# A change to a kernel

A Trainium2 kernel in raw Bass. Each change is traced through the code before it is run; then its result is given, and at the end why.

## The inputs

From the reference program:

~~~python
D_MODEL = 1024
BATCH = 1
SEQ = 2048
DEPTH = 1
DEC_BATCH = 8
DEC_SEQ = 8
PAST_LEN = 16384
PAGE_SIZE = 128
N_META = 16
HEAD_DIM = 64
ATT_HEADS = D_MODEL // HEAD_DIM
KV_HEADS = ATT_HEADS // 4
GQA_GROUP = ATT_HEADS // KV_HEADS
ATT_WIDTH = ATT_HEADS * HEAD_DIM
KV_WIDTH = KV_HEADS * HEAD_DIM
WINDOW = 128
ATT_SCALE = HEAD_DIM ** -0.5
ML_HEADS = 4
ML_WIDTH = D_MODEL
ML_DHEAD = ML_WIDTH // ML_HEADS
CHUNK = 128
ROPE_THETA = 10000.0
RMS_EPS = 1e-6
IN_WIDTHS = (ATT_WIDTH, KV_WIDTH, KV_WIDTH, ATT_WIDTH, ML_WIDTH, ML_WIDTH, ML_WIDTH, ML_WIDTH, ML_WIDTH, ML_HEADS, ML_HEADS, D_MODEL, D_MODEL)
N_IN = sum(IN_WIDTHS)
F_GATE_OFF = sum(IN_WIDTHS[:10])
kernel_name = "hybrid_swa_sink_mlstm_gated_merge_step"
_drawn_inputs = setup_inputs
def setup_inputs(seed: int = 0) -> dict:
    key = jax.random.key(seed)
    ks = jax.random.split(key, 20)
    f32 = jnp.float32
    x_prompt = jax.random.normal(ks[0], (BATCH, SEQ, D_MODEL), f32)
    x_sample = jax.random.normal(ks[1], (DEC_BATCH, DEC_SEQ, D_MODEL), f32)
    cache_win_k = jax.random.normal(ks[2], (DEPTH, DEC_BATCH, WINDOW, KV_HEADS, HEAD_DIM), f32)
    cache_win_v = jax.random.normal(ks[3], (DEPTH, DEC_BATCH, WINDOW, KV_HEADS, HEAD_DIM), f32)
    cache_meta_k = jax.random.normal(ks[4], (DEPTH, DEC_BATCH, N_META, KV_HEADS, HEAD_DIM), f32)
    cache_meta_v = jax.random.normal(ks[5], (DEPTH, DEC_BATCH, N_META, KV_HEADS, HEAD_DIM), f32)
    state_C = 0.05 * jax.random.normal(ks[6], (DEPTH, DEC_BATCH, ML_HEADS, ML_DHEAD, ML_DHEAD), f32)
    state_n = 0.1 * jnp.abs(jax.random.normal(ks[7], (DEPTH, DEC_BATCH, ML_HEADS, ML_DHEAD), f32))
    state_m = jax.random.normal(ks[8], (DEPTH, DEC_BATCH, ML_HEADS), f32)
    meta_tokens = jax.random.normal(ks[9], (N_META, D_MODEL), f32)
    g_pre = 1.0 + 0.05 * jax.random.normal(ks[10], (DEPTH, D_MODEL), f32)
    w_in = jax.random.normal(ks[11], (DEPTH, D_MODEL, N_IN), f32) * (D_MODEL ** -0.5)
    b_in = 0.02 * jax.random.normal(ks[12], (DEPTH, N_IN), f32)
    b_in = b_in.at[:, F_GATE_OFF:F_GATE_OFF + ML_HEADS].add(jnp.linspace(3.0, 6.0, ML_HEADS, dtype=f32))
    sinks = 0.5 * jax.random.normal(ks[13], (DEPTH, ATT_HEADS), f32)
    w_pa = jax.random.normal(ks[14], (DEPTH, ATT_WIDTH, D_MODEL), f32) * (ATT_WIDTH ** -0.5)
    w_pb = jax.random.normal(ks[15], (DEPTH, ML_WIDTH, D_MODEL), f32) * (ML_WIDTH ** -0.5)
    w_out = jax.random.normal(ks[16], (DEPTH, D_MODEL, D_MODEL), f32) * (D_MODEL ** -0.5)
    g_post = 1.0 + 0.05 * jax.random.normal(ks[17], (DEPTH, D_MODEL), f32)
    return {"x_prompt": x_prompt, "x_sample": x_sample,
            "cache_win_k": cache_win_k, "cache_win_v": cache_win_v,
            "cache_meta_k": cache_meta_k, "cache_meta_v": cache_meta_v,
            "state_C": state_C, "state_n": state_n, "state_m": state_m,
            "meta_tokens": meta_tokens, "g_pre": g_pre, "w_in": w_in, "b_in": b_in, "sinks": sinks,
            "w_pa": w_pa, "w_pb": w_pb, "w_out": w_out, "g_post": g_post}
def setup_inputs(seed=0):
    import zlib
    import numpy as np
    out = dict(_drawn_inputs(seed))
    spreads = {}
    factors = {'sinks': 8.0}
    for name, (base, spread) in spreads.items():
        noise = np.random.default_rng([zlib.crc32(name.encode()), seed]).standard_normal(out[name].shape)
        drawn = base * np.exp(spread * noise) if base else spread * noise
        out[name] = __import__('jax').numpy.asarray(drawn.astype(out[name].dtype))
    for name, factor in factors.items():
        out[name] = (out[name] * factor).astype(out[name].dtype)
    return out
~~~

## The kernel

This version passes the check below. Parts that the changes do not touch are left out, as marked.

~~~python
from contextlib import ExitStack
import numpy as np
import concourse.bass as bass
from concourse import mybir
F32 = mybir.dt.float32
F32R = mybir.dt.float32r
ACT = mybir.ActivationFunctionType
ALU = mybir.AluOpType
AX_X = mybir.AxisListType.X
P = 128
D = 1024
KT = D // P
# ... lines 13 to 22 left out
HD = 64
# ... lines 24 to 26 left out
MD = 256
# ... lines 28 to 37 left out
C_QM = C_ZA + HEADS * HD
C_KM = C_QM + D
C_VM = C_KM + D
C_OM = C_VM + D
C_ZM = C_OM + D
# ... lines 43 to 46 left out
W_COLS = 5 * MD
STG = 4
def mlstm_chunks(h):
    cols = [c + h * MD + j * P for c in (C_QM, C_KM, C_VM, C_OM, C_ZM) for j in range(MD // P)]
# ... lines 51 to 58 left out
def all_chunks():
    chunks, ml, at = [], [], []
# ... lines 61 to 69 left out
def const_arrays():
# ... lines 71 to 96 left out
    rows = [np.concatenate([mixed, no, no], 1), np.concatenate([meta, no, ok], 1),
# ... lines 98 to 113 left out
        for row in range(P):
# ... lines 115 to 143 left out
def load_chunk(eng, k, c):
# ... lines 145 to 149 left out
    slot = staged(k, c)
    done = k.stage_landed[stage_slot(k, c)]
    if m == "kv":
        for i, cc in enumerate((C_KA, C_VA)):
            src = k.w_in[:, cc + col * HD:cc + (col + 1) * HD].rearrange("(t p) n -> p t n", p=P)
# ... lines 155 to 179 left out
def prelude(nc, k):
    with ExitStack() as ctx:
# ... lines 182 to 185 left out
        def sem(name):
            return k.sem(name)
# ... lines 188 to 222 left out
        rows = sb("rows", [MH * NT, 2, P])
# ... lines 224 to 305 left out
        def _(act):
            def square(t, u, landed):
# ... lines 308 to 312 left out
                nc.scalar.activation(sd[:, u:u + 1], ss[:, u:u + 1], ACT.Sqrt, bias=eps[:, 0:1],
                                     scale=1.0 / D).then_inc(sd_done, 1)
# ... lines 315 to 321 left out
            def gate_rows(t, u):
# ... lines 323 to 325 left out
                nc.scalar.activation(ifrow[:, bass.ds(t, 1), :].rearrange("p a b -> p (a b)"),
                                     p_if[u][0:2 * MH, 0:P], ACT.Identity,
                                     bias=bif[:, 0:1]).then_inc(if_row, 1)
# ... lines 329 to 365 left out
        def _(dve):
            def scale(t, u):
# ... lines 368 to 389 left out
            count = [0]
# ... lines 391 to 501 left out
def load_h(eng, k, n, u, tile, landed_before):
# ... lines 503 to 505 left out
    src = k.h_t[tile] if isinstance(tile, int) else k.h_t[bass.ds(tile, 1)].rearrange("a p j n -> (a p) j n")
# ... lines 507 to 524 left out
def mlstm(nc, k):
    A, B, C = 0, 2 * MD, 4 * MD
    with ExitStack() as ctx:
# ... lines 528 to 531 left out
        def sem(name):
            return k.sem(name)
        bias = sb("ml_bias", [P, 2, W_COLS])
# ... lines 535 to 537 left out
        to = sb("ml_to", [P, MD])
# ... lines 539 to 541 left out
        rows = sb("ml_rows", [P, 2, 2, P])
# ... lines 543 to 565 left out
        tanh_ready, zo_ready, gate_ready = sem("tanh_ready"), sem("zo_ready"), sem("gate_ready")
# ... lines 567 to 575 left out
        c_out, n_tr, n_row = sem("c_out"), sem("n_tr"), sem("n_row")
# ... lines 577 to 582 left out
        def prepared(n):
            unit, part = (n - 1) // 3, (n - 1) % 3
# ... lines 585 to 601 left out
        def _(sp):
# ... lines 603 to 605 left out
            def load_rows(n, u):
                sp.wait_ge(wlog_ready, n - 1)
                src = k.rows_t[n:n + 1] if isinstance(n, int) else k.rows_t[bass.ds(n, 1)]
                sp.dma_start(rows[:, u], src.to_broadcast([P, 2, P])).then_inc(rows_in[u], 16)
            def load_prep(unit):
                s, kt = unit // KH, unit % KH
                for half in range(2):
                    src = k.weights[s][half * LW + kt * P:half * LW + (kt + 1) * P]
# ... lines 614 to 677 left out
        def _(act):
            for c in (8, 9):
                act_split_chunk(nc, k, c)
            def slot(h, t, n, u, half):
# ... lines 682 to 689 left out
                nc.scalar.activation(kw[:, :], qk[:, MD:2 * MD], ACT.Copy,
                                     scale=k.wl_col[:, h, bass.ds(t, 1)]).then_inc(kw_ready, 1)
                if isinstance(t, int) and t == 0:
# ... lines 693 to 695 left out
                    for b in range(NB):
                        nc.scalar.activation(kwz[:, b, :], kw[:, :], ACT.Copy,
                                             scale=k.seqcol[:, 0, b:b + 1]).then_inc(kwz_ready, 1)
# ... lines 699 to 768 left out
        def _(dve):
# ... lines 770 to 792 left out
            def slot(h, t, n, u, half):
# ... lines 794 to 832 left out
                if tile0:
                    if h >= 2:
                        dve.wait_ge(c_out, 16 * (h - 1))
# ... lines 836 to 885 left out
            def splits(h, t, part):
                for block_free, count, c in split_plan(h, t, part):
                    dve.wait_ge(block_free, count)
# ... lines 889 to 893 left out
        def _(pe):
# ... lines 895 to 898 left out
            def proj_ab(h, n, u, bank, col, width, done, free, nchunks):
# ... lines 900 to 905 left out
                project(nc, bank[:, 0:width], k.h_hi[:, u], k.h_lo[:, u], k, col, width).then_inc(done, 1)
# ... lines 907 to 1010 left out
def attention(nc, k):
    BASE = MH * NT
    QC, KC, VC, ZC = 0, GRP * HD, GRP * HD + HD, GRP * HD + 2 * HD
    NK = NMETA + 2 * P
    W = GRP * HD
    with ExitStack() as ctx:
# ... lines 1017 to 1020 left out
        def sem(name):
            return k.sem("at_" + name)
        bias = sb("bias", [P, 2, ZC + W])
# ... lines 1024 to 1089 left out
        waited, early_in = sem("waited"), sem("early_in")
# ... lines 1091 to 1100 left out
        def _(sp):
            def load_bias(a):
                for c, width, at in ((C_QA, W, QC), (C_KA, HD, KC), (C_VA, HD, VC), (C_ZA, W, ZC)):
                    src = k.b_in[0:1, c + a * width:c + (a + 1) * width]
                    sp.dma_start(bias[:, a % 2, at:at + width], src.to_broadcast([P, width])).then_inc(bias_in, 16)
# ... lines 1106 to 1115 left out
            for dst, src in ((kwin, k.cache_win_k), (vwin, k.cache_win_v)):
                sp.dma_start(dst[:, :, :], src[0].rearrange("b w h d -> w b (h d)")).then_inc(cache_in, 16)
            for dst, src in ((kmeta, k.cache_meta_k), (vmeta, k.cache_meta_v)):
                sp.dma_start(dst[:, :], src[0].rearrange("b w h d -> (b w) (h d)")).then_inc(cache_in, 16)
# ... lines 1120 to 1125 left out
            def slot(a, t, m, u, half):
# ... lines 1127 to 1139 left out
                if isinstance(t, int) and t == 0 and a + 1 == KVH:
                    sp.wait_ge(k.w_lo_ready, len(k.chunks))
                    sp.wait_ge(k.w_hi_ready, len(k.chunks))
# ... lines 1143 to 1154 stand in the diff
                        sp.dma_start(om[0, 0, :, a], kvo[0:NMETA, j]).then_inc(kv_out, 16)
                        for b in range(NB):
# ... lines 1157 to 1164 left out
            sp.wait_ge(yt_ready, last_m + 1)
            sp.dma_start(y_dram(KVH - 1, NPT), yt[:, last_m % 2]).then_inc(y_out[last_m % 2], 16)
# ... lines 1167 to 1173 stand in the diff
        def _(pool):
            nc.gpsimd.memset(vs[:, :, :], 0.0).then_inc(setup, 1)
# ... lines 1176 to 1204 left out
        def _(act):
            def slot(a, t, m, u, half):
# ... lines 1207 to 1217 left out
                nc.scalar.activation(zt[:, :], z[:, u], ACT.Tanh, scale=0.5).then_inc(zt_ready, 1)
# ... lines 1219 to 1226 left out
                if not is_first(m, 1):
# ... lines 1228 to 1230 left out
                    nc.scalar.activation(yt[:, 1 - u], p_b[:, W:2 * W].rearrange("p (j c) -> p j c", c=P),
                                         ACT.Copy, scale=0.5).then_inc(yt_ready, 1)
# ... lines 1233 to 1269 left out
            nc.scalar.activation(yt[:, last_m % 2], p_b[:, W:2 * W].rearrange("p (j c) -> p j c", c=P),
                                 ACT.Copy, scale=0.5).then_inc(yt_ready, 1)
        @block.vector
        def _(dve):
            V = nc.vector
            def evict_a(a, m):
# ... lines 1276 to 1279 left out
                V.tensor_tensor(qkv[:, :], p_a[:, 0:ZC], bias[:, a % 2, 0:ZC], ALU.add).then_inc(qkv_ready, 1)
# ... lines 1281 to 1291 left out
            def rotate(a, m, u):
# ... lines 1293 to 1298 left out
                V.tensor_tensor(qr[:, u, 0:n, 1, :], ra[:, :, 1, :], rb[:, :, 0, :], ALU.add).then_inc(rot_ready, 1)
                V.tensor_tensor(qr[:, u, n, 0, :], ra[:, GRP, 0, :], rb[:, GRP, 1, :], ALU.subtract)
                V.tensor_tensor(qr[:, u, n, 1, :], ra[:, GRP, 1, :], rb[:, GRP, 0, :], ALU.add).then_inc(rot_ready, 1)
# ... lines 1302 to 1307 left out
            def evict_z(a, m, u):
                dve.wait_ge(bias_in, 64 * (a + 1))
                dve.wait_ge(proj_b, m + 1)
                V.tensor_tensor(z[:, u], p_b[:, 0:W], bias[:, a % 2, ZC:ZC + W], ALU.add).then_inc(z_ready, 1)
# ... lines 1312 to 1323 left out
            def slot(a, t, m, u, half):
# ... lines 1325 to 1363 left out
                V.tensor_tensor(esl[:, :], nmx[:, :], sink[:, sk:sk + GRP], ALU.add).then_inc(den_step, 1)
# ... lines 1365 to 1371 left out
                V.tensor_tensor(den[:, :], rs[:, :], es[:, :], ALU.add).then_inc(den_step, 1)
# ... lines 1373 to 1403 left out
            def samples(a, m):
# ... lines 1405 to 1411 left out
                for i in range(2):
# ... lines 1413 to 1420 left out
                    V.tensor_tensor(sst[:, i, 3:4], sst[:, i, 1:2], sinks_s[:, 0, a:a + 1], ALU.add).then_inc(smp_dve, 1)
                for i in range(2):
                    dve.wait_ge(smp_act, c0 + 4 + 2 * i)
                    V.tensor_tensor(sst[:, i, 5:6], sst[:, i, 2:3], sst[:, i, 4:5], ALU.add).then_inc(smp_dve, 1)
# ... lines 1425 to 1436 left out
        def _(pe):
            T = nc.tensor
            def ready(a, m, u, free):
# ... lines 1440 to 1518 left out
            def samples(a, m, u):
# ... lines 1520 to 1532 left out
                for i in range(2):
                    rows = qts[:, 4 * i:4 * i + 4, :, :]
# ... lines 1535 to 1547 left out
                for i in range(2):
                    o = (p_t, p_o)[i]
                    cols = slice(i * HD, (i + 1) * HD)
# ... lines 1551 to 1568 left out
LW = 512
KH = KT // 2
NA = 4
N_PASS = 5
GA, PA, GB, PB, OUT = range(N_PASS)
N_ITEM = 1 + NPT // 2
N_PAIR_ITEMS = N_ITEM - 1
N_SINGLE, N_PAIR = 4, 7
N_PROD = N_SINGLE + N_PAIR * N_PAIR_ITEMS
Q_ALL = N_PASS * N_PROD
G_ALL = N_PASS * N_ITEM
# ... lines 1580 to 1585 stand in the diff
R11, R12, R21, R22 = range(4)
RAW_OF = {B11: R11, T1: R11, T2: R11, B21: R21, T3: R12, B22: R22, T4: R21}
SINGLE_SLOT = (T3, B22, B11, B21)
P1, P5, P6, P2, P7, P3, P4 = range(7)
STORING = (GA, PA, GB, OUT)
SCALING = (PA, PB, OUT)
GATING = (GA, GB)
def place(q):
    s, j = q // N_PROD, q % N_PROD
    i = min(j // N_PAIR, N_PAIR_ITEMS)
    return s, i, j - N_PAIR * i
def first_product(g):
    return g // N_ITEM * N_PROD + N_PAIR * (g % N_ITEM)
def is_single(g):
    return g % N_ITEM == N_PAIR_ITEMS
def begins(q):
# ... lines 1602 to 1604 left out
    return G_ALL if q == Q_ALL else None
# ... lines 1606 to 1609 left out
def tile_rows(g):
    return (0,) if is_single(g) else (2 * (g % N_ITEM) + 1, 2 * (g % N_ITEM) + 2)
def row_order(g, row):
    return 2 * (g % N_ITEM) + row
# ... lines 1614 to 1619 stand in the diff
        old = at[-1]
        at.append([old[FORMER[b]] if b in FORMER else spare[(B11, T1).index(b)] for b in range(N_PAIR)])
        spare = [old[B11], old[B21]]
    return at
SLOT_AT = block_slots()
def split_count(q):
    return q - sum(q > p for p in SPLIT_BEFORE)
def last_use(s, slot):
    if slot in SINGLE_SLOT:
        return first_product(N_ITEM * s + N_PAIR_ITEMS) + SINGLE_SLOT.index(slot) + 1
    return first_product(N_ITEM * s + N_PAIR_ITEMS - 1) + slot + 1
def freed_by(s, slot):
    if slot in FORMER:
        return last_use(s - 1, FORMER[slot])
# ... lines 1634 to 1652 stand in the diff
            return ctx.enter_context(nc.sbuf_tensor("tl_" + name, shape, dt))
        def pb(name):
            return ctx.enter_context(nc.psum_tensor("tl_bank_" + name, [P, 512], F32))
        def sem(name):
            return k.sem("tl_" + name)
        w_rest = sb("w", [P, 2, 2, KH, LW], F32R)
        raw = [k.h_raw, sb("raw", [P, 2, KT, P])]
        sums = sb("sums", [P, 4, KH, P])
        t1 = sb("t1", [P, LW])
        u2 = sb("u2", [P, LW])
        p5 = sb("p5", [P, LW])
        p7 = sb("p7", [P, LW])
        c = sb("c", [P, 2, D])
        e = sb("e", [P, 4, D])
        bias = sb("bias", [P, D + LW])
        small = sb("small", [P, 8])
        eps, ss, sd, rstd = small[:, 0:1], small[:, 1:3], small[:, 3:5], small[:, 5:7]
# ... lines 1670 to 1675 stand in the diff
        raw_in = [sem("raw_in0"), sem("raw_in1")]
        sums_ready, a_hi, a_lo, prod = sem("sums_ready"), sem("a_hi"), sem("a_lo"), sem("prod")
# ... lines 1678 to 1684 stand in the diff
        merged = [sem("merged0"), sem("merged1")]
        mt_tr, mt_ready, mt_out = sem("mt_tr"), sem("mt_ready"), [sem("mt_out0"), sem("mt_out1")]
# ... lines 1687 to 1689 left out
        def raw_block(g, row, half):
            return raw[g % 2][:, row, half * KH:(half + 1) * KH, :]
        def raw_count(g):
            return 16 * (g // 2 + g % 2)
        def a_part(q, part):
            return k.a_all[:, part, RING[q % NA]]
        def w_row(at, part, t):
            if at < 2:
                return k.w_early[:, at, part, t, :]
            if at < 6:
                return k.w_all[:, at % 2, KH * part + t, (at // 2 - 1) * LW:(at // 2) * LW]
            if at == 6:
                return k.w_all[:, :, KH * part + t, 2 * LW:W_COLS]
            return w_rest[:, at - 7, part, t, :]
        def operand(g, j):
            if is_single(g):
# ... lines 1706 to 1708 left out
        def sum_count(g, j):
            if is_single(g):
                return sums_before(g) + 1 if j == 1 else None
# ... lines 1712 to 1735 stand in the diff
                    sp.wait_ge(mt_out[0], 16 * (row_order(g, n - 1) + 1))
                    sp.wait_ge(mt_out[1], 16 * (row_order(g, n - 1) + 1))
                src = (k.h_t[t:t + n], k.y_t[t:t + n, :, 0:KT], k.h_t[t:t + n], k.y_t[t:t + n, :, KT:2 * KT],
                       k.m_t[t:t + n])[s]
                sp.dma_start(raw[g % 2][:, 0:n], src.rearrange("a p j n -> p a j n")).then_inc(raw_in[g % 2], 16)
            def load_bias(col):
                sp.dma_start(bias[:, 0:D], k.b_in[0:1, col:col + D].to_broadcast([P, D])).then_inc(bias_in, 16)
# ... lines 1743 to 1749 stand in the diff
                    if t == 0:
                        sp.dma_start(e[S0:P, 0], k.x_sample.rearrange("b t d -> (b t) d")).then_inc(e_in[0], 16)
# ... lines 1752 to 1768 stand in the diff
                        sp.dma_start(k.m_t[t, :, j * KH:(j + 1) * KH], mt[:, j * KH:(j + 1) * KH]).then_inc(mt_out[j], 16)
# ... lines 1770 to 1776 stand in the diff
                        sp.dma_start(k.o_y_p[0, (t - 1) * P:t * P], e[:, row]).then_inc(c_out[row], 16)
            def begun(q):
                g = begins(q)
                return g if g is not None and 0 < g < G_ALL else None
# ... lines 1781 to 1783 left out
            load_raw(1)
            load_bias(C_GA)
# ... lines 1786 to 1793 stand in the diff
                    load_raw(g + 1)
                if q == first_product(N_ITEM * PA + 1):
                    sp.wait_ge(c21_ready, N_PAIR_ITEMS)
                    sp.wait_ge(u2b_ready, N_PAIR_ITEMS)
# ... lines 1798 to 1800 left out
                if q == first_product(N_ITEM * OUT) + 2:
                    sp.wait_ge(merged[0], N_ITEM)
                    sp.dma_start(gpost, k.g_post.to_broadcast([P, D])).then_inc(gpost_in, 16)
# ... lines 1804 to 1811 stand in the diff
                g = ended(q - 1, 0)
# ... lines 1813 to 1819 stand in the diff
                    store(g, 1)
                g = begun(q - 2)
                if g is not None and not is_single(g) and (g // N_ITEM in (PA, PB) or g == N_ITEM * OUT):
                    load_e(g, 1)
                g = ended(q - 3, 0)
                if g is not None and g // N_ITEM == OUT:
                    store(g, 0)
                g = ended(q - 4, 0)
                if g is not None and g // N_ITEM == PB:
                    store(g, 0)
                g = begun(q - 4)
                if g is not None and g // N_ITEM == PB and not is_single(g):
                    load_pa(g, 1)
                g = begun(q - 5)
                if g is not None and g > N_ITEM * OUT:
                    load_e(g, 0)
                g = ended(q - 5, 1)
                if g is not None and g // N_ITEM == OUT:
                    store(g, 1)
                g = ended(q - 6, 1)
                if g is not None and g // N_ITEM == PB:
                    store(g, 1)
# ... lines 1842 to 1849 stand in the diff
            def make_sums(g, which):
                n = sums_before(g)
                if g:
                    pool.wait_ge(raw_in[g % 2], raw_count(g))
                if is_single(g):
                    if which == 0:
                        pool.wait_ge(a_lo, split_count(first_product(g - 1) + P5 + 1))
                        G.tensor_tensor(sums[:, 0], raw_block(g, 0, 0), raw_block(g, 0, 1),
                                        ALU.add).then_inc(sums_ready, 1)
                    return
                before, pair_before = first_product(g - 1), g > 0 and not is_single(g - 1)
                if which == 0:
                    if g:
                        pool.wait_ge(a_lo, split_count(before + (P5 if pair_before else 1) + 1))
                    G.tensor_tensor(sums[:, 0], raw_block(g, 1, 0), raw_block(g, 1, 1),
                                    ALU.add).then_inc(sums_ready, 1)
# ... lines 1866 to 1880 left out
            def finish(g, row):
# ... lines 1882 to 1884 left out
                if s == PB:
                    pool.wait_ge(scaled[row], row_uses(SCALING, g, row))
                    pool.wait_ge(e_in[2 + row], 16 * row_uses((PB,), g, row))
                    G.tensor_tensor(c[:, row], c[:, row], e[:, 2 + row], ALU.add).then_inc(merged[row], 1)
                elif s == OUT:
                    pool.wait_ge(normed, row_order(g, row) + 1)
                    pool.wait_ge(e_in[row], 16 * row_uses(SCALING, g, row))
                    G.tensor_tensor(e[:, row], c[:, row], e[:, row], ALU.add).then_inc(scaled[row], 1)
            def make_db(n):
                pool.wait_ge(bias_in, 16 * n)
                G.tensor_tensor(db, bias[:, LW:D], bias[:, 0:LW], ALU.subtract).then_inc(db_ready, 1)
# ... lines 1896 to 1900 left out
            for g in range(G_ALL + 1):
# ... lines 1902 to 1913 left out
                if not is_single(g):
                    pool.wait_ge(u2_ready, m + 1)
                    if s in GATING:
                        G.tensor_tensor(t1[:, :], u2[:, :], db, ALU.add).then_inc(u2b_ready, 1)
                        pool.wait_ge(u2b_ready, m + 1 if s == GA else m + 1 - N_PAIR_ITEMS)
                    pool.wait_ge(p5_ready, m + 1)
                    G.tensor_tensor(p5[:, :], p5[:, :], t1[:, :] if s in GATING else u2[:, :],
                                    ALU.add).then_inc(s5_ready, 1)
                if not is_single(g):
# ... lines 1923 to 1925 left out
                    G.tensor_tensor(c[:, 1, LW:D], p5[:, :], p7[:, :], ALU.add).then_inc(c22_ready, 1)
        @block.scalar
        def _(act):
            A = nc.scalar
            def split_operand(q):
# ... lines 1931 to 1938 left out
                A.activation(a_part(q, 0), operand(g, j), ACT.Copy,
                             scale=-1.0 if negated(g, j) else 1.0).then_inc(a_hi, 1)
            def gate(g, row):
                if row == 0:
                    act.wait_ge(c11_ready, g + 1)
                    act.wait_ge(c12_ready, g + 1)
# ... lines 1945 to 1951 stand in the diff
                    act.wait_ge(c11_ready, g + 1)
                    act.wait_ge(c12_ready, g + 1)
# ... lines 1954 to 1956 left out
                if n == 1:
                    act.wait_ge(merged[1], N_PAIR_ITEMS)
# ... lines 1959 to 1963 left out
                A.activation(junk, c[:, row], ACT.Square, accum_out=ss[:, row:row + 1]).then_inc(ss_ready, 1)
# ... lines 1965 to 1967 left out
                A.activation(sd[:, row:row + 1], ss[:, row:row + 1], ACT.Sqrt, bias=eps,
                             scale=1.0 / D).then_inc(sd_ready, 1)
            def evict_mt(g, row):
                n = row_order(g, row)
                act.wait_ge(mt_tr, n + 1)
                if n == 0:
                    act.wait_ge(c21_ready, pairs_before(N_ITEM * PB))
                    act.wait_ge(c11_ready, N_ITEM * PB)
                    act.wait_ge(c12_ready, N_ITEM * PB)
                    act.wait_ge(u2b_ready, 2 * N_PAIR_ITEMS)
                for j in range(2):
                    if n:
                        act.wait_ge(mt_out[j], 16 * n)
                    A.activation(mt[:, j * KH:(j + 1) * KH, :], bank_t[j][:, :].rearrange("p (j n) -> p j n", n=P),
                                 ACT.Copy, scale=0.5).then_inc(mt_ready, 1)
            split_operand(1)
            split_operand(2)
            for q in range(Q_ALL + 6):
                if 0 < q <= Q_ALL:
# ... lines 1987 to 1992 left out
                    elif j == P1 and s not in GATING:
# ... lines 1994 to 1998 left out
                        A.activation(t1[:, :], bank_x[par][:, :], ACT.Copy).then_inc(t1_ready, 1)
                    elif j == P5:
# ... lines 2001 to 2003 left out
                        A.activation(p5[:, :], bank_z[par][:, :], ACT.Copy).then_inc(p5_ready, 1)
                    elif j == P7:
# ... lines 2006 to 2008 left out
                        A.activation(p7[:, :], bank_y[par][:, :], ACT.Copy).then_inc(p7_ready, 1)
# ... lines 2010 to 2025 left out
        def _(dve):
# ... lines 2027 to 2036 left out
            def scale_row(g, row, cols):
                dve.wait_ge(e_in[row], 16 * row_uses(SCALING, g, row))
                V.scalar_tensor_tensor(out=c[:, row, cols], in0=e[:, row, cols], scalar=1.0, in1=c[:, row, cols],
                                       op0=ALU.add, op1=ALU.mult).then_inc(scaled[row], 1)
            def evict_single(g, j):
                s, par = g // N_ITEM, g % 2
                bank = (bank_x if j == 3 else bank_z)[par]
                ready = c11_ready if j == 3 else c12_ready
                cols = slice(0, LW) if j == 3 else slice(LW, D)
# ... lines 2046 to 2057 stand in the diff
                        dve.wait_ge(c12_ready, g + 1)
                        dve.sem_inc(scaled[0], 1)
            def evict_pair(g, j):
                s, par, m = g // N_ITEM, g % 2, pairs_before(g)
                if j == P1 and s in GATING:
# ... lines 2063 to 2066 left out
                    dve.wait_ge(bias_in, 16 if s == GA else 32)
                    V.tensor_tensor(t1[:, :], bank_x[par][:, :], bias[:, 0:LW], ALU.add).then_inc(t1_ready, 1)
                elif j == P6:
# ... lines 2070 to 2074 left out
                    V.tensor_tensor(u2[:, :], bank_y[par][:, :], t1[:, :], ALU.add).then_inc(u2_ready, 1)
                elif j == P2:
                    c_free(dve, g, 0)
                    if s in GATING:
                        V.tensor_tensor(c[:, 0, 0:LW], bank_x[par][:, :], bias[:, 0:LW], ALU.add).then_inc(c11_ready, 1)
                    elif s == OUT:
                        V.tensor_copy(c[:, 0, 0:LW], bank_x[par][:, :]).then_inc(c11_ready, 1)
                    else:
                        dve.wait_ge(e_in[0], 16 * row_uses(SCALING, g, 0))
                        V.scalar_tensor_tensor(out=c[:, 0, 0:LW], in0=e[:, 0, 0:LW], scalar=1.0, in1=bank_x[par][:, :],
                                               op0=ALU.add, op1=ALU.mult).then_inc(c11_ready, 1)
                elif j == P3:
                    if s in GATING:
                        dve.wait_ge(u2b_ready, m + 1 if s == GA else m + 1 - N_PAIR_ITEMS)
                    V.tensor_tensor(c[:, 0, LW:D], bank_z[par][:, :], t1[:, :] if s in GATING else u2[:, :],
                                    ALU.add).then_inc(c12_ready, 1)
# ... lines 2091 to 2094 left out
                elif j == P4:
                    c_free(dve, g, 1)
                    V.tensor_tensor(c[:, 1, 0:LW], bank_y[par][:, :], u2[:, :], ALU.add).then_inc(c21_ready, 1)
# ... lines 2098 to 2132 left out
        def _(pe):
            T = nc.tensor
            def transposes(g, row):
                pe.wait_ge(merged[row], row_uses((PB,), g, row))
                if row_order(g, row):
                    pe.wait_ge(mt_ready, 2 * row_order(g, row))
                for j in range(KT):
                    last = T.transpose(bank_t[j // KH][:, (j % KH) * P:(j % KH + 1) * P], c[:, row, j * P:(j + 1) * P],
                                       k.ident[:, :])
                last.then_inc(mt_tr, 1)
            def bank_of(bank, at):
                return bank[:, :].rearrange("p (c n) -> p c n", c=2) if at == 6 else bank[:, :]
            def product(q):
                s, i, j = place(q)
                g = N_ITEM * s + i
                par, m = g % 2, pairs_before(g)
                slot = SINGLE_SLOT[j] if is_single(g) else j
# ... lines 2150 to 2155 stand in the diff
                    bank, fresh = (bank_z if j < 2 else bank_x)[par], j in (0, 2)
                    if j == 0:
# ... lines 2158 to 2160 left out
                else:
                    bank = {P1: bank_x, P2: bank_x, P5: bank_z, P3: bank_z, P6: bank_y, P7: bank_y, P4: bank_y}[j][par]
# ... lines 2163 to 2165 left out
                    elif j == P5 and g > 1:
# ... lines 2167 to 2191 left out
def hybrid_layer(nc, k):
    with ExitStack() as ctx:
        def sb(name, shape, dt=F32):
            return ctx.enter_context(nc.sbuf_tensor(name, shape, dt))
        def sem(name):
            return ctx.enter_context(nc.semaphore(name))
        k.sem = sem
        k.chunks, k.ML, k.AT = all_chunks()
        k.landed, slot_total = [], [0] * (2 * STG)
        for c, (m, _, _) in enumerate(k.chunks):
            slot_total[stage_slot(k, c)] += 32 if m == "kv" else 16
            k.landed.append(slot_total[stage_slot(k, c)])
        k.h_t = nc.dram_tensor("h_t", [NT, P, KT, P], F32).ap()
        k.y_t = nc.dram_tensor("y_t", [NT, P, 2 * KT, P], F32).ap()
        k.rows_t = nc.dram_tensor("rows_t", [MH * NT, 2, P], F32).ap()
        k.ga_t = nc.dram_tensor("ga_t", [NT, P, D], F32).ap()
# ... lines 2208 to 2213 stand in the diff
        with nc.sbuf_tensor("stage", [P, STG, KT, P], F32) as k.stage, nc.sbuf_tensor("prep_raw", [P, 4, LW], F32) as k.prep_raw:
            pass
        k.w_early = sb("w_early", [P, 2, 2, KH, LW], F32R)
        k.w_all = sb("w_all", [P, 2, KT, W_COLS], F32R)
        k.w_hi, k.w_lo = k.w_all[:, 0], k.w_all[:, 1]
        k.h_raw = sb("h_raw", [P, 2, KT, P])
        k.a_all = sb("a_all", [P, 2, NA, KH, P], F32R)
# ... lines 2221 to 2258 left out
    k.sem = mixer_sem
# ... lines 2260 to 2265 left out
    k.sem = stage_sem
# ... lines 2267 to 2282 left out
        self.w_in, self.w_pa, self.w_pb, self.w_out = ins["w_in"][0], ins["w_pa"][0], ins["w_pb"][0], ins["w_out"][0]
# ... lines 2284 to 2312 left out
~~~

## The check

Each version is built for the chip and then run in the instruction-level simulator with its race detector on. The run must end, and the outputs must be finite and agree with the reference within bounds. A version can fail by a data race, a semaphore race, a deadlock, NaN or inf, wrong values, a read of memory that it has not written, or a refusal by the build. The simulator fills memory that was never written with NaN and refuses most reads of bytes that still belong to an earlier tile.

## Change 1, to the kernel above

~~~diff
--- before.py
+++ after.py
@@ -1143,12 +1143,14 @@
                     sp.wait_ge(proj_a, m)
                     sp.wait_ge(proj_b, m)
                     for slot in range(4):
-                        load_block(sp, k, 0, slot, None, early_in)
+                        for part in range(2):
+                            load_block(sp, k, 0, slot, part, None, early_in)
                 if is_last(t) and a + 1 == KVH:
                     sp.wait_ge(proj_a, m + 1)
                     sp.wait_ge(proj_b, m + 1)
                     for slot in range(4, N_PAIR):
-                        load_block(sp, k, 0, slot, None, early_in)
+                        for part in range(2):
+                            load_block(sp, k, 0, slot, part, None, k.late_in)
                 if isinstance(t, int) and t == 0:
                     sp.wait_ge(kvo_ready, 4 * a + 2)
                     for j, (om, osm) in enumerate(((k.o_p_mk, k.o_s_wk), (k.o_p_mv, k.o_s_wv))):
@@ -1167,7 +1169,7 @@
             for s in y_out:
                 sp.wait_ge(s, 16 * (last_m + 1) // 2)
             sp.wait_ge(kv_out, 16 * KVH * (2 * NB + 4))
-            sp.wait_ge(early_in, 16 * (N_PAIR + 1))
+            sp.wait_ge(early_in, 32 * 4)
             sp.wait_ge(k.h_lo_ready, (MH + KVH) * NT + 1)
             sp.wait_ge(k.h_in[1], 16 * ((MH + KVH) * NT // 2 + 1))
         @block.gpsimd
@@ -1580,6 +1582,7 @@
 B11, T1, T2, B21, T3, B22, T4 = range(7)
 PREP = (B11, T1, B21, T3, B22, T2, T4)
 FORMER = {T2: T1, B21: T2, T3: T4, B22: T3, T4: B22}
+LOAD_AT = {T2: (-9, -8), B21: (-6, -4), T3: (-3, -2), B22: (-1, 0), T4: (2, 3)}
 N_SLOT = 9
 RING = (0, 2, 3, 1)
 SPLIT_BEFORE = (0, 3)
@@ -1614,6 +1617,8 @@
 def row_uses(passes, g, row):
     s, i = g // N_ITEM, g % N_ITEM
     return (N_ITEM - row) * passes.index(s) + i + 1
+def stores(g):
+    return 16 * (N_PAIR_ITEMS * STORING.index(g // N_ITEM) + g % N_ITEM + 1)
 def block_slots():
     at, spare = [list(range(N_PAIR))], [N_PAIR, N_PAIR + 1]
     for s in range(1, N_PASS):
@@ -1634,19 +1639,22 @@
     return last_use(s - 2, (B11, B21)[(B11, T1).index(slot)]) if s > 1 else None
 def load_count(s, slot):
     at = SLOT_AT[s][slot]
-    return (32 if at == 6 else 16) * sum(SLOT_AT[r].count(at) for r in range(1, s + 1))
-def load_block(eng, k, s, slot, w_rest, landed):
+    return (64 if at == 6 else 32) * sum(SLOT_AT[r].count(at) for r in range(1, s + 1))
+def load_begins(s, slot, part):
+    if slot in FORMER:
+        return first_product(N_ITEM * s) + LOAD_AT[slot][part]
+    return first_product(N_ITEM * (s - 1) + 2) + 2 * (slot == T1) + part
+def load_block(eng, k, s, slot, part, w_rest, landed):
     at = SLOT_AT[s][slot]
-    src = k.w_split[s, slot]
+    src, rows = k.w_split[s, slot, :, part], slice(KH * part, KH * (part + 1))
     if at == 6:
-        for a in range(2):
-            eng.dma_start(k.w_all[:, a, :, 2 * LW:W_COLS].bitcast(F32),
-                          src[:, :, :, a * (LW // 2):(a + 1) * (LW // 2)].rearrange("p a t n -> p (a t) n")).then_inc(landed, 16)
+        for i in range(2):
+            eng.dma_start(k.w_all[:, i, rows, 2 * LW:W_COLS].bitcast(F32),
+                          src[:, :, i * (LW // 2):(i + 1) * (LW // 2)]).then_inc(landed, 16)
     elif 2 <= at < 6:
-        eng.dma_start(k.w_all[:, at % 2, :, (at // 2 - 1) * LW:(at // 2) * LW].bitcast(F32),
-                      src.rearrange("p a t n -> p (a t) n")).then_inc(landed, 16)
+        eng.dma_start(k.w_all[:, at % 2, rows, (at // 2 - 1) * LW:(at // 2) * LW].bitcast(F32), src).then_inc(landed, 16)
     else:
-        eng.dma_start((k.w_early[:, at] if at < 2 else w_rest[:, at - 7]).bitcast(F32), src).then_inc(landed, 16)
+        eng.dma_start((k.w_early[:, at, part] if at < 2 else w_rest[:, at - 7, part]).bitcast(F32), src).then_inc(landed, 16)
 def tail(nc, k):
     with ExitStack() as ctx:
         def sb(name, shape, dt=F32):
@@ -1670,6 +1678,7 @@
         db = bias[:, D:]
         mt = bias[:, 0:D].rearrange("p (j n) -> p j n", n=P)
         gpost, junk = e[:, 2], e[:, 3]
+        c_single = e[:, 2]
         bank_x, bank_y, bank_z = [pb("x0"), pb("x1")], [pb("y0"), pb("y1")], [pb("z0"), pb("z1")]
         bank_t = [pb("t0"), pb("t1")]
         w_in = [sem(f"w_in{i}") for i in range(N_SLOT)]
@@ -1678,7 +1687,7 @@
         t1_ready, u2_ready, u2b_ready = sem("t1_ready"), sem("u2_ready"), sem("u2b_ready")
         p5_ready, p7_ready, s5_ready = sem("p5_ready"), sem("p7_ready"), sem("s5_ready")
         c11_ready, c12_ready, c21_ready, c22_ready = sem("c11"), sem("c12"), sem("c21"), sem("c22")
-        c_out = [sem("c_out0"), sem("c_out1")]
+        c_out, single_out = [sem("c_out0"), sem("c_out1")], sem("single_out")
         e_in = [sem(f"e_in{i}") for i in range(4)]
         scaled = [sem("scaled0"), sem("scaled1")]
         tanh_ready = [sem("tanh0"), sem("tanh1")]
@@ -1712,24 +1721,39 @@
             return sums_before(g) + 1 + (P5, P6, P7, P3).index(j) if j in (P5, P6, P7, P3) else None
         def negated(g, j):
             return is_single(g) and j == 0
+        def c_row(g, row):
+            return c_single if is_single(g) and g // N_ITEM < PB else c[:, row]
+        def wait_stored(eng, g, row):
+            if is_single(g) and g // N_ITEM < PB:
+                eng.wait_ge(single_out, 16 * (STORING.index(g // N_ITEM) + 1))
+            else:
+                eng.wait_ge(c_out[row], stores(g))
+        def stored(g, row):
+            return single_out if is_single(g) and g // N_ITEM < PB else c_out[row]
         def row_before(g, row):
-            return g - 2 if row == 1 and is_single(g - 1) else g - 1
+            if row == 1 or g // N_ITEM <= PB:
+                return g - 2 if is_single(g - 1) else g - 1
+            return g - 1
         def c_free(eng, g, row):
+            if is_single(g) and g // N_ITEM < PB:
+                if g > N_ITEM:
+                    wait_stored(eng, g - N_ITEM, row)
+                return
             h = row_before(g, row)
             if h < 0:
                 return
             if h // N_ITEM == OUT:
                 eng.wait_ge(scaled[row], row_uses(SCALING, h, row))
             elif h // N_ITEM in STORING:
-                eng.wait_ge(c_out[row], 16 * row_uses(STORING, h, row))
+                wait_stored(eng, h, row)
             else:
                 eng.wait_ge(mt_tr, row_order(h, row) + 1)
         @block.sync
         def _(sp):
-            def load_weights(s, slot):
+            def load_weights(s, slot, part):
                 if freed_by(s, slot) is not None:
                     sp.wait_ge(prod, freed_by(s, slot))
-                load_block(sp, k, s, slot, w_rest, w_in[SLOT_AT[s][slot]])
+                load_block(sp, k, s, slot, part, w_rest, w_in[SLOT_AT[s][slot]])
             def load_raw(g):
                 s, t, n = g // N_ITEM, tile_rows(g)[0], len(tile_rows(g))
                 if s == OUT:
@@ -1743,7 +1767,7 @@
             def load_e(g, row):
                 s, t, n = g // N_ITEM, tile_rows(g)[row], row_uses(SCALING, g, row)
                 if s == OUT and g % N_ITEM:
-                    sp.wait_ge(c_out[row], 16 * (row_uses(STORING, g, row) - 1))
+                    wait_stored(sp, g - 1, row)
                 elif n > 1:
                     sp.wait_ge(scaled[row], n - 1)
                 if s == OUT:
@@ -1752,17 +1776,19 @@
                     else:
                         sp.dma_start(e[:, row], k.x_prompt[0, (t - 1) * P:t * P]).then_inc(e_in[row], 16)
                 else:
-                    sp.wait_ge(c_out[row], 16 * row_uses(STORING, g - N_ITEM, row))
+                    wait_stored(sp, g - N_ITEM, row)
                     sp.dma_start(e[:, row], (k.ga_t if s == PA else k.gb_t)[t]).then_inc(e_in[row], 16)
             def load_pa(g, row):
                 if row_uses((PB,), g, row) > 1:
                     sp.wait_ge(merged[row], row_uses((PB,), g, row) - 1)
+                elif row == 0:
+                    wait_stored(sp, N_ITEM * PB - 1, 0)
                 sp.dma_start(e[:, 2 + row], k.pa_t[tile_rows(g)[row]]).then_inc(e_in[2 + row], 16)
             def store(g, row):
                 s, t = g // N_ITEM, tile_rows(g)[row]
                 if s in GATING:
                     sp.wait_ge(tanh_ready[row], row_uses(GATING, g, row))
-                    sp.dma_start((k.ga_t if s == GA else k.gb_t)[t], c[:, row]).then_inc(c_out[row], 16)
+                    sp.dma_start((k.ga_t if s == GA else k.gb_t)[t], c_row(g, row)).then_inc(stored(g, row), 16)
                 elif s == PB:
                     for j in range(2):
                         sp.wait_ge(mt_ready, 2 * row_order(g, row) + j + 1)
@@ -1770,7 +1796,7 @@
                 else:
                     sp.wait_ge(scaled[row], row_uses(SCALING, g, row))
                     if s == PA:
-                        sp.dma_start(k.pa_t[t], c[:, row]).then_inc(c_out[row], 16)
+                        sp.dma_start(k.pa_t[t], c_row(g, row)).then_inc(stored(g, row), 16)
                     elif t == 0:
                         sp.dma_start(k.o_y_s.rearrange("b t d -> (b t) d"), e[S0:P, row]).then_inc(c_out[row], 16)
                     else:
@@ -1786,8 +1812,9 @@
             for q in range(Q_ALL + 8):
                 for s in range(1, N_PASS):
                     for slot in range(N_PAIR):
-                        if q == (freed_by(s, slot) if slot in FORMER else first_product(N_ITEM * (s - 1) + 2)):
-                            load_weights(s, slot)
+                        for part in range(2):
+                            if q == load_begins(s, slot, part):
+                                load_weights(s, slot, part)
                 g = begun(q + 3)
                 if g is not None and g + 1 < G_ALL:
                     sp.wait_ge(a_lo, split_count(first_product(g)))
@@ -1804,8 +1831,6 @@
                 g = begun(q + 6)
                 if g is not None and g // N_ITEM in (PA, PB) and g % N_ITEM == 0:
                     load_e(g, 0)
-                    if g // N_ITEM == PB:
-                        load_pa(g, 0)
                 g = begun(q)
                 if g is not None and (g // N_ITEM in (PA, PB) and g % N_ITEM or g == N_ITEM * OUT):
                     load_e(g, 0)
@@ -1813,7 +1838,7 @@
                 if g is not None and g // N_ITEM in (GA, PA, GB):
                     store(g, 0)
                 g = begun(q - 2)
-                if g is not None and g // N_ITEM == PB and g % N_ITEM:
+                if g is not None and g // N_ITEM == PB:
                     load_pa(g, 0)
                 g = ended(q - 2, 1)
                 if g is not None and g // N_ITEM in (GA, PA, GB):
@@ -1842,8 +1867,9 @@
                 g = begun(q - 7)
                 if g is not None and g > N_ITEM * OUT and not is_single(g):
                     load_e(g, 1)
-            sp.wait_ge(c_out[0], 16 * N_ITEM * len(STORING))
-            sp.wait_ge(c_out[1], 16 * N_PAIR_ITEMS * len(STORING))
+            wait_stored(sp, G_ALL - 1, 0)
+            wait_stored(sp, G_ALL - 2, 1)
+            sp.wait_ge(single_out, 16 * 3)
         @block.gpsimd
         def _(pool):
             G = nc.gpsimd
@@ -1945,7 +1971,7 @@
                 else:
                     act.wait_ge(c21_ready, pairs_before(g) + 1)
                     act.wait_ge(c22_ready, pairs_before(g) + 1)
-                A.activation(c[:, row], c[:, row], ACT.Tanh, scale=0.5).then_inc(tanh_ready[row], 1)
+                A.activation(c_row(g, row), c_row(g, row), ACT.Tanh, scale=0.5).then_inc(tanh_ready[row], 1)
             def mean_square(g, row):
                 n = row_order(g, row) + 1
                 if row == 0:
@@ -2046,12 +2072,12 @@
                 c_free(dve, g, 0)
                 if s in GATING:
                     dve.wait_ge(bias_in, 16 if s == GA else 32)
-                    V.tensor_tensor(c[:, 0, cols], bank[:, :], bias[:, cols], ALU.add).then_inc(ready, 1)
+                    V.tensor_tensor(c_row(g, 0)[:, cols], bank[:, :], bias[:, cols], ALU.add).then_inc(ready, 1)
                 elif s == OUT:
-                    V.tensor_copy(c[:, 0, cols], bank[:, :]).then_inc(ready, 1)
+                    V.tensor_copy(c_row(g, 0)[:, cols], bank[:, :]).then_inc(ready, 1)
                 else:
                     dve.wait_ge(e_in[0], 16 * row_uses(SCALING, g, 0))
-                    V.scalar_tensor_tensor(out=c[:, 0, cols], in0=e[:, 0, cols], scalar=1.0, in1=bank[:, :],
+                    V.scalar_tensor_tensor(out=c_row(g, 0)[:, cols], in0=e[:, 0, cols], scalar=1.0, in1=bank[:, :],
                                            op0=ALU.add, op1=ALU.mult).then_inc(ready, 1)
                     if j == 3:
                         dve.wait_ge(c11_ready, g + 1)
@@ -2150,6 +2176,8 @@
                 at = SLOT_AT[s][slot]
                 if i == 0 and s:
                     pe.wait_ge(w_in[at], load_count(s, slot))
+                if q in range(4, N_PAIR):
+                    pe.wait_ge(k.late_in, (32, 64, 128)[q - 4])
                 if q not in SPLIT_BEFORE:
                     pe.wait_ge(a_lo, split_count(q + 1))
                 if is_single(g):
@@ -2208,6 +2236,7 @@
         k.gb_t = nc.dram_tensor("gb_t", [NT, P, D], F32).ap()
         k.pa_t = nc.dram_tensor("pa_t", [NT, P, D], F32).ap()
         k.m_t = nc.dram_tensor("m_t", [NT, P, KT, P], F32).ap()
+        k.late_in = sem("late_in")
         k.w_split = nc.dram_tensor("w_split", [N_PASS, N_PAIR, P, 2, KH, LW], F32).ap()
         k.weights = (k.w_in[:, C_GA:C_GA + D], k.w_pa, k.w_in[:, C_GB:C_GB + D], k.w_pb, k.w_out)
         k.ident = sb("ident", [P, P])
~~~

### Trace

1. The diff in order.
- Attention `sp`: slots 0..3 load in two parts on `early_in`; slots 4..6 load in two parts on the new `k.late_in`. The closing wait becomes `early_in >= 32 * 4`.
- `LOAD_AT`, `stores`, `load_begins`: timing and count tables.
- `load_count` doubles; `load_block` takes `part` and moves half of the block.
- `c_single = e[:, 2]` and `single_out`: the single item of GA, PA and GB leaves `c[:, 0]`.
- `c_row`, `wait_stored`, `stored`, `row_before`, `c_free`: redirected buffers and waits.
- `load_weights`, `load_e`, `load_pa`, `store`, the `sp` schedule and final waits: changed to match.
- `gate` and `evict_single`: use `c_row`.
- `product`: PE waits on `k.late_in` at q = 4, 5, 6 with 32, 64, 128.
- `k.late_in = sem("late_in")` in `hybrid_layer`.

2. Counts of the first loads. `SLOT_AT[0]` is 0..6. Slots 0..3 issue 2 DMAs of 16 each, 32 per slot and 128 in all. The wait `sp.wait_ge(early_in, 32 * 4)` asks for the full total, so it covers all four slots. Slot 4 adds 32 to `late_in`, slot 5 adds 32, and slot 6 adds 64 (two parts, two `i` each). The running totals 32, 64, 128 equal PE's constants, so nothing hangs on arithmetic.

3. Shapes. `k.w_split[s, slot, :, part]` is [128, 4, 512]. For at = 4, `k.w_all[:, 0, rows, 512:1024]` is [128, 4, 512]. For at = 6, 1024:1280 is 256 wide, and the source slice is LW//2 = 256. For at < 2, `k.w_early[:, at, part]` is [128, 4, 512]. All agree, and each leading dim is the partition.

4. Does each of PE's `late_in` waits name particular bytes? `sp` runs `for slot in range(4, N_PAIR)` and `for part in range(2)` with nothing between the starts. Eight DMAs are therefore in flight: two for slot 4, two for slot 5, four for slot 6, all adding to one semaphore. In the tail, at q = 4, PE runs `pe.wait_ge(k.late_in, 32)` and then reads the slot 4 block. No printed wait on `late_in` comes earlier; the attention end waits on `early_in`, not on `late_in`. The Trainium skill's DMA page says completion is not FIFO per issuing engine, and that two DMAs in flight on one semaphore can fill each other's count. If nothing else orders them, 32 can be made of slot 5 or slot 6 increments while part of slot 4 is still landing. At q = 5, 64 has the same weakness. Only 128 at q = 6 is a full total. This suspicion stays open: different increments may meet the wait at 32.

5. Could some other order save it? The loads are gated by `proj_a` and `proj_b`, which precede all eight alike and do not separate them. PE has products 0..3 first, but time is not an order. A barrier at the block's end would order the engines' instructions; by itself it does not wait for these eight SP loads. No printed wait on `late_in` itself closes step 4.

6. Later weight loads. N_ITEM = 9, N_PAIR_ITEMS = 8, N_PROD = 60. For s = 1, T2 is freed at 42 + 7 + 2 = 51, and its parts load at q = 51 and 52. B21 is freed at 52, loads at 54 and 56. T3 is freed at 56, loads at 57 and 58. B22 is freed at 57, loads at 59 and 60. T4 is freed at 58, loads at 62 and 63, before product 66 uses it. B11 and T1 for s = 1 load at 14..17 into slots 7 and 8. For s = 2 they load at 74..77, after frees at 59 and 60. `load_begins` never precedes the freeing count, and `load_weights` waits on `prod` regardless.

7. Are the `w_in` waits of the same kind as `late_in`? There is one semaphore per physical slot, `load_count` is the full total of both parts, and the next load of that slot waits on `prod` past its last use. Only one block's increments are outstanding per semaphore, so these hold.

8. `c_single`, first trip g = 8 (GA single): `c_free` returns, as no earlier tail store from `e[:, 2]` exists. Middle trip g = 17: `wait_stored(eng, 8, 0)` asks `single_out >= 16`. Last trip g = 26: it asks for 32. Each store must finish before the next write, so `single_out` is never ambiguous.

9. `e[:, 2]` is also the `pa` buffer and `gpost`. For g = 27, `load_pa(g, 0)` waits `wait_stored(sp, 26, 0)`, that is `single_out >= 48`, after the GB single's store. `gpost` still waits `merged[0]` at N_ITEM. These overwrites are ordered.

10. `row_before` for row 0: g = 9 gives 7, so `c_out[0] >= 16*8`, the last pair store of GA. g = 27 gives 25, and `stores` gives 16*(8*2+8) = 384. g = 36 follows PB's single, which does use `c[:, 0]`, and gives 35 with `mt_tr`. The branch `g // N_ITEM <= PB` is exact.

11. Final waits: `c_out[0]` gets 8+8+8+9 = 33 stores, and `stores(44)` is 16*33. `c_out[1]` gets 32, and `stores(43)` is 16*32. `single_out` gets 3. All are reachable. `load_e` in OUT waits on g-1, a pair whenever g is not the first, so that count is right.

12. Do reads of `pa_t` see finished stores? Pair rows: `load_e` for PB waits on the GB stores, whose counts lie past PA's on the same semaphore. The single's `pa_t` store is covered by `single_out >= 48`. Those reads are ordered.

13. Weighing. The `c_single` rework and the split schedule hold together. The fault is in `pe.wait_ge(k.late_in, (32, 64, 128)[q - 4])`: partial counts on one semaphore shared by eight unordered DMAs, first met at product 4. The same defect would leave the slot 4 read unordered against its DMA. The ambiguous wait is the earlier form and is present on every schedule where the eight are issued together, so a semaphore race is forecast ahead of a data race.

Verdict before the run: it fails with a semaphore race (chance of passing: 13 in 100).

### Result

The version passed the check. It also gave the right result on a Trainium2 chip.

## Why change 1 passed

A near version failed with a semaphore race:

~~~text
SemaphoreRace: DVE (I-17572) waits for semaphore $141 tl_c_out0 >= 128, which can be met by SP (I-14235) (incremented it to 128) and also by SP (I-14246) (incremented it to 144): on hardware the wait may pass after either.
~~~

From that version to this one (the hunks that bear on the fault; 6 others are left out):

~~~diff
--- before.py
+++ after.py
@@ -1618,4 +1618,6 @@
     s, i = g // N_ITEM, g % N_ITEM
     return (N_ITEM - row) * passes.index(s) + i + 1
+def stores(g):
+    return 16 * (N_PAIR_ITEMS * STORING.index(g // N_ITEM) + g % N_ITEM + 1)
 def block_slots():
     at, spare = [list(range(N_PAIR))], [N_PAIR, N_PAIR + 1]
@@ -1686,5 +1688,5 @@
         p5_ready, p7_ready, s5_ready = sem("p5_ready"), sem("p7_ready"), sem("s5_ready")
         c11_ready, c12_ready, c21_ready, c22_ready = sem("c11"), sem("c12"), sem("c21"), sem("c22")
-        c_out = [sem("c_out0"), sem("c_out1")]
+        c_out, single_out = [sem("c_out0"), sem("c_out1")], sem("single_out")
         e_in = [sem(f"e_in{i}") for i in range(4)]
         scaled = [sem("scaled0"), sem("scaled1")]
@@ -1722,4 +1724,11 @@
         def c_row(g, row):
             return c_single if is_single(g) and g // N_ITEM < PB else c[:, row]
+        def wait_stored(eng, g, row):
+            if is_single(g) and g // N_ITEM < PB:
+                eng.wait_ge(single_out, 16 * (STORING.index(g // N_ITEM) + 1))
+            else:
+                eng.wait_ge(c_out[row], stores(g))
+        def stored(g, row):
+            return single_out if is_single(g) and g // N_ITEM < PB else c_out[row]
         def row_before(g, row):
             if row == 1 or g // N_ITEM <= PB:
@@ -1737,5 +1746,5 @@
                 eng.wait_ge(scaled[row], row_uses(SCALING, h, row))
             elif h // N_ITEM in STORING:
-                eng.wait_ge(c_out[row], 16 * row_uses(STORING, h, row))
+                wait_stored(eng, h, row)
             else:
                 eng.wait_ge(mt_tr, row_order(h, row) + 1)
@@ -1780,5 +1789,5 @@
                 if s in GATING:
                     sp.wait_ge(tanh_ready[row], row_uses(GATING, g, row))
-                    sp.dma_start((k.ga_t if s == GA else k.gb_t)[t], c_row(g, row)).then_inc(c_out[row], 16)
+                    sp.dma_start((k.ga_t if s == GA else k.gb_t)[t], c_row(g, row)).then_inc(stored(g, row), 16)
                 elif s == PB:
                     for j in range(2):
~~~

The easiest place to break is the first reuse of `c[:, 0]` after a single item. At g = 9, `row_before` gives 7, so DVE must know that pair item 7's store has finished. Item 8's single store now reads `c_single`, so DVE no longer waits for it, and it may be in flight beside store 7.

In the near version both stores incremented `c_out[row]`. `16 * row_uses(STORING, h, row)` with h = 7 gives 128. Item 7 counts to 128 and item 8 to 144, exactly the two SP increments in the message. That DVE's wait is this `c_free` call is likely, since the message does not name the line.

`return single_out if is_single(g) and g // N_ITEM < PB else c_out[row]` takes item 8 off that semaphore. `stores(7)` is still 128, but the next `c_out[0]` increment is item 9's store, which needs data that DVE writes after the wait. The rule comes from the message and from the DMA page: in-flight DMAs sharing a semaphore can fill each other's count.

No printed wait on `late_in` itself shows why `late_in >= 32` and `>= 64` were accepted. The printed hunks of the near-version diff do not touch them, but 6 hunks are left out; the message shown from its run names only `tl_c_out0`.

The trace in hindsight. Steps 4, 5 and 13 went wrong as a forecast. From `pe.wait_ge(k.late_in, (32, 64, 128)[q - 4])` they took a reported race "on every schedule". Step 5 moved from no printed wait on `late_in` to an open fault, without stating that parts of the tail's start are left out. The concern itself follows the DMA page. The passing version still has these waits; one right chip result does not prove them ordered there, and other timings were not run. The printed code alone did not settle the checker's answer.

Steps 8 to 10 recounted correctly (`single_out` 16 and 32 in step 8, 48 in step 9; `c_out[0]` 128 and 384 in step 10) but missed the decisive question: which increment past 128 is ordered neither after DVE's wait nor after the increments that the wait counts? With h = 7 and a single store that no longer gates `c[:, 0]`, the code shows that a shared semaphore would race and that `stored` prevents it. Step 10 called the branch exact from values only.

To carry over. When a change gives some stores their own buffer and drops a wait between them and their neighbours, check for each wait on the shared semaphore whether an increment that it does not count is ordered neither after the wait nor after the increments that it counts. A separate semaphore with recounted totals closes it.
